# Start the first projections of the mixing and feed-forward blocks before their RMS norm is known, and reorder the opening loads

A Trainium2 kernel in raw Bass, reviewed for correctness before it was run.

## The reference

~~~python
import jax, jax.numpy as jnp
from jax import lax
import numpy as np
import math
import jax
import jax.numpy as jnp
D_MODEL = 1024
BATCH = 1
SEQ = 512
DEPTH = 1
LRU_WIDTH = D_MODEL * 5 // 4
LRU_HEADS = 10
LRU_HEAD_DIM = LRU_WIDTH // LRU_HEADS
LRU_C = 8.0
LRU_CONV = 4
POOL_WIDTH = D_MODEL
POOL_WINDOWS = (2, 4, 8, 16)
POOL_GROUPS = len(POOL_WINDOWS)
POOL_GROUP_DIM = POOL_WIDTH // POOL_GROUPS
N_BRANCHES = 2
IN_WIDTH = LRU_WIDTH + POOL_WIDTH + N_BRANCHES * D_MODEL
D_FF = D_MODEL * 11 // 4
FFN_CONV = 3
RMS_EPS = 1e-6
def rms_norm(x, g):
    x32 = x.astype(jnp.float32)
    y = x32 * lax.rsqrt(jnp.mean(x32 * x32, axis=-1, keepdims=True) + RMS_EPS)
    return (y * g.astype(jnp.float32)).astype(x.dtype)
def depthwise_conv(x, w, b, left):
    k_width = w.shape[0]
    s = x.shape[1]
    xp = jnp.pad(x, ((0, 0), (left, k_width - 1 - left), (0, 0)))
    y = b
    for k in range(k_width):
        y = y + w[k] * xp[:, k:k + s]
    return y
def block_diag(x, w, b):
    bsz, s, _ = x.shape
    h, i, j = w.shape
    y = jnp.einsum('bshi,hij->bshj', x.reshape(bsz, s, h, i), w)
    return y.reshape(bsz, s, h * j) + b
def _lin_combine(left, right):
    a_l, b_l = left
    a_r, b_r = right
    return a_l * a_r, a_r * b_l + b_r
def rglru_direction(xc, wa, ba, wx, bx, lam, reverse):
    x32 = xc.astype(jnp.float32)
    r = jax.nn.sigmoid(block_diag(xc, wa, ba).astype(jnp.float32))
    i = jax.nn.sigmoid(block_diag(xc, wx, bx).astype(jnp.float32))
    log_a = -LRU_C * r * jax.nn.softplus(-lam.astype(jnp.float32))
    a = jnp.exp(log_a)
    b_in = jnp.sqrt(-jnp.expm1(2.0 * log_a)) * (i * x32)
    _, h = lax.associative_scan(_lin_combine, (a, b_in), axis=1, reverse=reverse)
    return h
def multiscale_pool(u):
    bsz, s, width = u.shape
    u32 = u.astype(jnp.float32)
    csum = jnp.concatenate([jnp.zeros((bsz, 1, width), jnp.float32),
                            jnp.cumsum(u32, axis=1)], axis=1)
    t = jnp.arange(s)
    outs = []
    for g, w in enumerate(POOL_WINDOWS):
        sl = slice(g * POOL_GROUP_DIM, (g + 1) * POOL_GROUP_DIM)
        cg = csum[..., sl]
        lo = jnp.clip(t - w // 2, 0, s - 1)
        hi = jnp.clip(t + w // 2 - 1, 0, s - 1)
        win_sum = jnp.take(cg, hi + 1, axis=1) - jnp.take(cg, lo, axis=1)
        count = (hi - lo + 1).astype(jnp.float32)[None, :, None]
        outs.append(win_sum / count - u32[..., sl])
    return jnp.concatenate(outs, axis=-1).astype(u.dtype)
def first_inputs(seed: int = 0) -> dict:
    key = jax.random.key(seed)
    ks = jax.random.split(key, 32)
    f32 = jnp.float32
    L = DEPTH
    def nrm(k, shape, scale):
        return jax.random.normal(k, shape, f32) * scale
    def gain(k, shape):
        return 1.0 + 0.05 * jax.random.normal(k, shape, f32)
    def lru_lambda(k):
        u = jax.random.uniform(k, (L, LRU_WIDTH), f32, 0.9, 0.999)
        s = u ** (1.0 / LRU_C)
        return jnp.log(s) - jnp.log1p(-s)
    return {
        "x": jax.random.normal(ks[0], (BATCH, SEQ, D_MODEL), f32),
        "g_mix": gain(ks[1], (L, D_MODEL)),
        "w_in": nrm(ks[2], (L, D_MODEL, IN_WIDTH), D_MODEL ** -0.5),
        "b_gate": nrm(ks[3], (L, N_BRANCHES * D_MODEL), 0.01),
        "conv_a_w": nrm(ks[4], (L, LRU_CONV, LRU_WIDTH), LRU_CONV ** -0.5),
        "conv_a_b": nrm(ks[5], (L, LRU_WIDTH), 0.01),
        "wa_f": nrm(ks[6], (L, LRU_HEADS, LRU_HEAD_DIM, LRU_HEAD_DIM), LRU_HEAD_DIM ** -0.5),
        "ba_f": nrm(ks[7], (L, LRU_WIDTH), 0.01),
        "wx_f": nrm(ks[8], (L, LRU_HEADS, LRU_HEAD_DIM, LRU_HEAD_DIM), LRU_HEAD_DIM ** -0.5),
        "bx_f": nrm(ks[9], (L, LRU_WIDTH), 0.01),
        "lam_f": lru_lambda(ks[10]),
        "wa_b": nrm(ks[11], (L, LRU_HEADS, LRU_HEAD_DIM, LRU_HEAD_DIM), LRU_HEAD_DIM ** -0.5),
        "ba_b": nrm(ks[12], (L, LRU_WIDTH), 0.01),
        "wx_b": nrm(ks[13], (L, LRU_HEADS, LRU_HEAD_DIM, LRU_HEAD_DIM), LRU_HEAD_DIM ** -0.5),
        "bx_b": nrm(ks[14], (L, LRU_WIDTH), 0.01),
        "lam_b": lru_lambda(ks[15]),
        "w_pool": nrm(ks[16], (L, POOL_GROUPS, POOL_GROUP_DIM, POOL_GROUP_DIM), POOL_GROUP_DIM ** -0.5),
        "b_pool": nrm(ks[17], (L, POOL_WIDTH), 0.01),
        "pool_scale": gain(ks[18], (L, POOL_WIDTH)),
        "p_a": nrm(ks[19], (L, LRU_WIDTH, D_MODEL), LRU_WIDTH ** -0.5),
        "p_b": nrm(ks[20], (L, POOL_WIDTH, D_MODEL), POOL_WIDTH ** -0.5),
        "w_out": nrm(ks[21], (L, D_MODEL, D_MODEL), D_MODEL ** -0.5),
        "g_ffn": gain(ks[22], (L, D_MODEL)),
        "w_up": nrm(ks[23], (L, D_MODEL, 2 * D_FF), D_MODEL ** -0.5),
        "conv_f_w": nrm(ks[24], (L, FFN_CONV, 2 * D_FF), FFN_CONV ** -0.5),
        "conv_f_b": nrm(ks[25], (L, 2 * D_FF), 0.01),
        "w_down": nrm(ks[26], (L, D_FF, D_MODEL), D_FF ** -0.5),
        "g_final": gain(ks[27], (D_MODEL,)),
    }
def first_block(x, g_mix, w_in, b_gate, conv_a_w, conv_a_b, wa_f, ba_f, wx_f, bx_f, lam_f,
              wa_b, ba_b, wx_b, bx_b, lam_b, w_pool, b_pool, pool_scale, p_a, p_b, w_out,
              g_ffn, w_up, conv_f_w, conv_f_b, w_down, g_final):
    for l in range(DEPTH):
        h = rms_norm(x, g_mix[l])
        proj = h @ w_in[l]
        u_a = proj[..., :LRU_WIDTH]
        u_b = proj[..., LRU_WIDTH:LRU_WIDTH + POOL_WIDTH]
        gate_logits = proj[..., LRU_WIDTH + POOL_WIDTH:] + b_gate[l]
        xa = depthwise_conv(u_a, conv_a_w[l], conv_a_b[l], LRU_CONV // 2)
        h_fwd = rglru_direction(xa, wa_f[l], ba_f[l], wx_f[l], bx_f[l], lam_f[l], False)
        h_bwd = rglru_direction(xa, wa_b[l], ba_b[l], wx_b[l], bx_b[l], lam_b[l], True)
        y_a = (h_fwd + h_bwd).astype(x.dtype) @ p_a[l]
        pooled = multiscale_pool(u_b)
        y_b = (block_diag(pooled, w_pool[l], b_pool[l]) * pool_scale[l]) @ p_b[l]
        gates = jax.nn.sigmoid(gate_logits.astype(jnp.float32)).astype(x.dtype)
        merged = gates[..., :D_MODEL] * y_a + gates[..., D_MODEL:] * y_b
        x = x + merged @ w_out[l]
        h = rms_norm(x, g_ffn[l])
        up = depthwise_conv(h @ w_up[l], conv_f_w[l], conv_f_b[l], FFN_CONV // 2)
        act = jax.nn.gelu(up[..., :D_FF], approximate=True) * up[..., D_FF:]
        x = x + act @ w_down[l]
    return rms_norm(x, g_final)
SSM_WIDTH = 512
SSM_GROUP = 16
SSM_GROUPS = SSM_WIDTH // SSM_GROUP
SSM_STATE = 64
ATT_HEADS = 8
ATT_HEAD_DIM = 64
ATT_WIDTH = ATT_HEADS * ATT_HEAD_DIM
KV_LATENT = 128
IDX_HEADS = 4
IDX_HEAD_DIM = 64
TOPK_MAX = 256
Q_BLOCK = 128
FFN_HIDDEN = ((-(-8 * D_MODEL // 3) + 255) // 256) * 256
IN_SIZES = (SSM_WIDTH, ATT_WIDTH, KV_LATENT, IDX_HEADS * IDX_HEAD_DIM, IDX_HEAD_DIM, IDX_HEADS, D_MODEL, D_MODEL)
D_IN = sum(IN_SIZES)
EPS = 1e-6
def rms_norm_2(x, g):
    xf = x.astype(jnp.float32)
    y = xf * lax.rsqrt(jnp.mean(xf * xf, axis=-1, keepdims=True) + EPS)
    return (y * g.astype(jnp.float32)).astype(x.dtype)
def split_cols(z, sizes):
    offs = []
    o = 0
    for s in sizes[:-1]:
        o += s
        offs.append(o)
    return jnp.split(z, offs, axis=-1)
def s5_branch(xs, a_re, a_im, log_dt, b_re, b_im, c_re, c_im, d_skip, w_glu, b_glu):
    bsz, seq, _ = xs.shape
    xg = xs.reshape(bsz, seq, SSM_GROUPS, SSM_GROUP)
    dt = jnp.exp(log_dt)[:, None]
    mag = jnp.exp(a_re * dt)
    ang = a_im * dt
    lb_re = mag * jnp.cos(ang)
    lb_im = mag * jnp.sin(ang)
    den = a_re * a_re + a_im * a_im
    coef_re = ((lb_re - 1.0) * a_re + lb_im * a_im) / den
    coef_im = (lb_im * a_re - (lb_re - 1.0) * a_im) / den
    bb_re = coef_re[..., None] * b_re - coef_im[..., None] * b_im
    bb_im = coef_re[..., None] * b_im + coef_im[..., None] * b_re
    bu_re = jnp.einsum('blgc,gpc->blgp', xg, bb_re)
    bu_im = jnp.einsum('blgc,gpc->blgp', xg, bb_im)
    ar = jnp.broadcast_to(lb_re, bu_re.shape)
    ai = jnp.broadcast_to(lb_im, bu_im.shape)
    def combine(e1, e2):
        a1r, a1i, b1r, b1i = e1
        a2r, a2i, b2r, b2i = e2
        nar = a1r * a2r - a1i * a2i
        nai = a1r * a2i + a1i * a2r
        nbr = a2r * b1r - a2i * b1i + b2r
        nbi = a2r * b1i + a2i * b1r + b2i
        return (nar, nai, nbr, nbi)
    _, _, s_re, s_im = lax.associative_scan(combine, (ar, ai, bu_re, bu_im), axis=1)
    y = jnp.einsum('blgp,gcp->blgc', s_re, c_re) - jnp.einsum('blgp,gcp->blgc', s_im, c_im)
    y = y.reshape(bsz, seq, SSM_WIDTH) + d_skip * xs
    y = jax.nn.gelu(y)
    z = y @ w_glu + b_glu
    val, gate = jnp.split(z, 2, axis=-1)
    return val * jax.nn.sigmoid(gate)
def dsa_branch(q, c_kv, q_idx, k_idx, w_idx, w_uk, w_uv):
    bsz, seq = q.shape[0], q.shape[1]
    topk = min(TOPK_MAX, seq // 4)
    nblk = seq // Q_BLOCK
    q_lat = jnp.einsum('blhd,chd->blhc', q, w_uk) * (ATT_HEAD_DIM ** -0.5)
    w_idx = w_idx * (IDX_HEADS ** -0.5)
    q_idx = q_idx * (IDX_HEAD_DIM ** -0.5)
    def to_blocks(t):
        return jnp.moveaxis(t.reshape((bsz, nblk, Q_BLOCK) + t.shape[2:]), 1, 0)
    key_pos = jnp.arange(seq)
    def one_block(args):
        blk, ql, qi, wi = args
        q_pos = blk * Q_BLOCK + jnp.arange(Q_BLOCK)
        rel = jax.nn.relu(jnp.einsum('bqhd,bkd->bqhk', qi, k_idx).astype(jnp.float32))
        iscore = jnp.einsum('bqhk,bqh->bqk', rel, wi.astype(jnp.float32))
        causal = key_pos[None, :] <= q_pos[:, None]
        iscore = jnp.where(causal[None], iscore, -jnp.inf)
        _, sel = lax.top_k(iscore, topk)
        valid = sel <= q_pos[None, :, None]
        c_sel = jax.vmap(lambda cb, ib: cb[ib])(c_kv, sel)
        logits = jnp.einsum('bqhc,bqkc->bhqk', ql, c_sel).astype(jnp.float32)
        logits = jnp.where(valid[:, None], logits, -jnp.inf)
        p = jax.nn.softmax(logits, axis=-1).astype(c_sel.dtype)
        return jnp.einsum('bhqk,bqkc->bqhc', p, c_sel)
    o = lax.map(one_block, (jnp.arange(nblk), to_blocks(q_lat), to_blocks(q_idx), to_blocks(w_idx)))
    o = jnp.moveaxis(o, 0, 1).reshape(bsz, seq, ATT_HEADS, KV_LATENT)
    out = jnp.einsum('blhc,chd->blhd', o, w_uv)
    return out.reshape(bsz, seq, ATT_WIDTH)
def second_inputs(seed: int = 0) -> dict:
    key = jax.random.key(seed)
    ks = jax.random.split(key, 27)
    f32 = jnp.float32
    def nrm(k, shape, s):
        return jax.random.normal(k, shape, f32) * s
    def gain(k, shape):
        return 1.0 + 0.05 * jax.random.normal(k, shape, f32)
    G, P, Cg = SSM_GROUPS, SSM_STATE, SSM_GROUP
    a_im0 = jnp.broadcast_to(jnp.pi * jnp.arange(P, dtype=f32), (DEPTH, G, P))
    return {
        'x': nrm(ks[0], (BATCH, SEQ, D_MODEL), 1.0),
        'c': nrm(ks[1], (BATCH, D_MODEL), 1.0),
        'w_mod': nrm(ks[2], (DEPTH, D_MODEL, 6 * D_MODEL), 0.5 * D_MODEL ** -0.5),
        'b_mod': nrm(ks[3], (DEPTH, 6 * D_MODEL), 0.01),
        'norm1_g': gain(ks[4], (DEPTH, D_MODEL)),
        'w_in': nrm(ks[5], (DEPTH, D_MODEL, D_IN), D_MODEL ** -0.5),
        'ssm_a_re': -0.5 + nrm(ks[6], (DEPTH, G, P), 0.01),
        'ssm_a_im': a_im0 + nrm(ks[7], (DEPTH, G, P), 0.01),
        'ssm_log_dt': jax.random.uniform(ks[8], (DEPTH, G), f32, math.log(1e-3), math.log(1e-1)),
        'ssm_b_re': nrm(ks[9], (DEPTH, G, P, Cg), (2 * Cg) ** -0.5),
        'ssm_b_im': nrm(ks[10], (DEPTH, G, P, Cg), (2 * Cg) ** -0.5),
        'ssm_c_re': nrm(ks[11], (DEPTH, G, Cg, P), (2 * P) ** -0.5),
        'ssm_c_im': nrm(ks[12], (DEPTH, G, Cg, P), (2 * P) ** -0.5),
        'ssm_d': nrm(ks[13], (DEPTH, SSM_WIDTH), 1.0),
        'w_ssm_glu': nrm(ks[14], (DEPTH, SSM_WIDTH, 2 * D_MODEL), SSM_WIDTH ** -0.5),
        'b_ssm_glu': nrm(ks[15], (DEPTH, 2 * D_MODEL), 0.01),
        'kv_norm_g': gain(ks[16], (DEPTH, KV_LATENT)),
        'idx_k_norm_g': gain(ks[17], (DEPTH, IDX_HEAD_DIM)),
        'w_uk': nrm(ks[18], (DEPTH, KV_LATENT, ATT_HEADS, ATT_HEAD_DIM), KV_LATENT ** -0.5),
        'w_uv': nrm(ks[19], (DEPTH, KV_LATENT, ATT_HEADS, ATT_HEAD_DIM), KV_LATENT ** -0.5),
        'w_attn_proj': nrm(ks[20], (DEPTH, ATT_WIDTH, D_MODEL), ATT_WIDTH ** -0.5),
        'w_out': nrm(ks[21], (DEPTH, D_MODEL, D_MODEL), D_MODEL ** -0.5),
        'norm2_g': gain(ks[22], (DEPTH, D_MODEL)),
        'w_ffn_gate': nrm(ks[23], (DEPTH, D_MODEL, FFN_HIDDEN), D_MODEL ** -0.5),
        'w_ffn_up': nrm(ks[24], (DEPTH, D_MODEL, FFN_HIDDEN), D_MODEL ** -0.5),
        'w_ffn_down': nrm(ks[25], (DEPTH, FFN_HIDDEN, D_MODEL), FFN_HIDDEN ** -0.5),
        'final_g': gain(ks[26], (D_MODEL,)),
    }
def second_block(x, c, w_mod, b_mod, norm1_g, w_in, ssm_a_re, ssm_a_im, ssm_log_dt, ssm_b_re, ssm_b_im, ssm_c_re, ssm_c_im, ssm_d, w_ssm_glu, b_ssm_glu, kv_norm_g, idx_k_norm_g, w_uk, w_uv, w_attn_proj, w_out, norm2_g, w_ffn_gate, w_ffn_up, w_ffn_down, final_g):
    bsz, seq, _ = x.shape
    h = x
    cond = jax.nn.silu(c)
    for layer in range(DEPTH):
        mod = cond @ w_mod[layer] + b_mod[layer]
        shift1, scale1, gate1, shift2, scale2, gate2 = jnp.split(mod[:, None, :], 6, axis=-1)
        u = rms_norm_2(h, norm1_g[layer]) * (1.0 + scale1) + shift1
        xs, q, ckv, qi, ki, wi, ga, gb = split_cols(u @ w_in[layer], IN_SIZES)
        y_ssm = s5_branch(xs, ssm_a_re[layer], ssm_a_im[layer], ssm_log_dt[layer], ssm_b_re[layer], ssm_b_im[layer], ssm_c_re[layer], ssm_c_im[layer], ssm_d[layer], w_ssm_glu[layer], b_ssm_glu[layer])
        y_att = dsa_branch(q.reshape(bsz, seq, ATT_HEADS, ATT_HEAD_DIM), rms_norm_2(ckv, kv_norm_g[layer]), qi.reshape(bsz, seq, IDX_HEADS, IDX_HEAD_DIM), rms_norm_2(ki, idx_k_norm_g[layer]), wi, w_uk[layer], w_uv[layer]) @ w_attn_proj[layer]
        merged = jax.nn.sigmoid(ga) * y_ssm + jax.nn.sigmoid(gb) * y_att
        h = h + gate1 * (merged @ w_out[layer])
        u2 = rms_norm_2(h, norm2_g[layer]) * (1.0 + scale2) + shift2
        ffn = (jax.nn.silu(u2 @ w_ffn_gate[layer]) * (u2 @ w_ffn_up[layer])) @ w_ffn_down[layer]
        h = h + gate2 * ffn
    return rms_norm_2(h, final_g)
def setup_inputs(seed=0):
    out = dict(first_inputs(seed))
    for name, value in second_inputs(seed + 1).items():
        if name != "x":
            out[name + "_2"] = value
    return out
def reference(
    x, g_mix, w_in, b_gate, conv_a_w, conv_a_b, wa_f, ba_f, wx_f, bx_f, lam_f, wa_b, ba_b, wx_b,
    bx_b, lam_b, w_pool, b_pool, pool_scale, p_a, p_b, w_out, g_ffn, w_up, conv_f_w, conv_f_b,
    w_down, g_final, c_2, w_mod_2, b_mod_2, norm1_g_2, w_in_2, ssm_a_re_2, ssm_a_im_2,
    ssm_log_dt_2, ssm_b_re_2, ssm_b_im_2, ssm_c_re_2, ssm_c_im_2, ssm_d_2, w_ssm_glu_2,
    b_ssm_glu_2, kv_norm_g_2, idx_k_norm_g_2, w_uk_2, w_uv_2, w_attn_proj_2, w_out_2, norm2_g_2,
    w_ffn_gate_2, w_ffn_up_2, w_ffn_down_2, final_g_2,
):
    x = first_block(
        x, g_mix, w_in, b_gate, conv_a_w, conv_a_b, wa_f, ba_f, wx_f, bx_f, lam_f, wa_b, ba_b,
        wx_b, bx_b, lam_b, w_pool, b_pool, pool_scale, p_a, p_b, w_out, g_ffn, w_up, conv_f_w,
        conv_f_b, w_down, g_final,
    )
    return second_block(
        x, c_2, w_mod_2, b_mod_2, norm1_g_2, w_in_2, ssm_a_re_2, ssm_a_im_2, ssm_log_dt_2,
        ssm_b_re_2, ssm_b_im_2, ssm_c_re_2, ssm_c_im_2, ssm_d_2, w_ssm_glu_2, b_ssm_glu_2,
        kv_norm_g_2, idx_k_norm_g_2, w_uk_2, w_uv_2, w_attn_proj_2, w_out_2, norm2_g_2,
        w_ffn_gate_2, w_ffn_up_2, w_ffn_down_2, final_g_2,
    )
_drawn_inputs = setup_inputs
def setup_inputs(seed=0):
    import zlib
    import numpy as np
    out = dict(_drawn_inputs(seed))
    spreads = {}
    factors = {'b_gate': 8.0,
     'ba_f': 8.0,
     'bx_f': 8.0,
     'ba_b': 8.0,
     'bx_b': 8.0,
     'b_pool': 8.0,
     'conv_f_b': 7.528,
     'b_mod_2': 5.779,
     'norm1_g_2': 8.0,
     'ssm_a_re_2': 64.0,
     'ssm_a_im_2': 64.0,
     'ssm_log_dt_2': 64.0,
     'ssm_b_re_2': 64.0,
     'ssm_b_im_2': 64.0,
     'ssm_c_re_2': 64.0,
     'ssm_c_im_2': 64.0,
     'b_ssm_glu_2': 46.898,
     'kv_norm_g_2': 8.0,
     'idx_k_norm_g_2': 8.0,
     'norm2_g_2': 3.892}
    for name, (base, spread) in spreads.items():
        noise = np.random.default_rng([zlib.crc32(name.encode()), seed]).standard_normal(out[name].shape)
        drawn = base * np.exp(spread * noise) if base else spread * noise
        out[name] = jnp.asarray(drawn.astype(out[name].dtype))
    for name, factor in factors.items():
        out[name] = (out[name] * factor).astype(out[name].dtype)
    return out
~~~

## The kernel before

This version passed the check below.

Parts that the change does not touch are left out, as marked.

~~~python
from itertools import chain
from contextlib import ExitStack
import numpy as np
import concourse.bass as bass
from concourse import mybir
F32 = mybir.dt.float32
F32R = mybir.dt.float32r
ALU = mybir.AluOpType
ACT = mybir.ActivationFunctionType
AX_X = mybir.AxisListType.X
S = 512
UB = 8
NRAW = 3
NHL = 3
LOOK = 2
NBLK = 1976
NUNIT = NBLK // UB
EPS = 1e-6
GATE_STOPS = (1, 3, 5)
S5_LATE = 1
FILL = (0.95, 0.5, 1.2)
S5_PACE = (1.1, 1.55)
UP_STEPS = (1, 1, 0, 1, 0, 1) + (0, 1) * 8
GATES_A = (0, 1, 1, 1, 1, 1, 1, 1, 0, 0, 0)
SHARE = (2, 2, 2, 2, 4, 4, 2, 2, 2, 2, 0)
GLU_ON = ("dve", "dve")
NORM_LO = ("dve", "dve")
NORM_HI = ("act", "act")
YS_ON = ("act", "pool")
MERGE_HI = "act"
FFN2_HI = "act"
NEG = -3.0e38
BIG = 1.0e30
VECS = [
    ("g_mix", 8), ("b_gate", 16), ("conv_a_w", 40), ("conv_a_b", 10),
    ("ba_f", 10), ("bx_f", 10), ("ba_b", 10), ("bx_b", 10), ("lam_f", 10), ("lam_b", 10),
    ("b_pool", 8), ("pool_scale", 8), ("g_ffn", 8), ("conv_f_w", 132), ("conv_f_b", 44),
    ("g_final", 8), ("c_2", 8), ("b_mod_2", 48), ("norm1_g_2", 8), ("ssm_a_re_2", 16),
    ("ssm_a_im_2", 16), ("ssm_log_dt_2", 16), ("ssm_d_2", 4), ("b_ssm_glu_2", 16),
    ("kv_norm_g_2", 1), ("idx_k_norm_g_2", 1), ("norm2_g_2", 8), ("final_g_2", 8),
]
VOFF = {}
NV = 0
for _n, _c in VECS:
    VOFF[_n] = NV
    NV += _c
class Engine:
    def __init__(self, eng, sem):
        self.eng, self.sem, self.n, self.seen = eng, sem, 0, {}
    def wait(self, *marks):
        for m in marks:
            if m is None:
                continue
            if isinstance(m, list):
                self.wait(*m)
                continue
            sem, value = m
            if self.seen.get(id(sem), 0) < value:
                self.seen[id(sem)] = value
                self.eng.wait_ge(sem, value)
    def mark(self, ins):
        self.n += 1
        ins.then_inc(self.sem, 1)
        return (self.sem, self.n)
    def op(self, fn, *args, w=(), **kw):
        self.wait(*w)
        return self.mark(fn(*args, **kw))
    def now(self):
        return (self.sem, self.n) if self.n else None
class Banks:
    def __init__(self, aps):
# ... lines 72 to 77 left out
class Bank:
    def __init__(self, pool, ap, old):
        self.pool, self.ap, self.old, self.made = pool, ap, old, None
    def give(self, *marks):
        self.pool.free.append((self.ap, list(marks)))
class Places:
    def __init__(self, nc, base, n):
# ... lines 85 to 97 left out
    def run(self, n):
        have = dict(self.free)
        start = next(i for i in sorted(have) if all(i + k in have for k in range(n)))
        old = [m for k in range(n) for m in have[start + k]]
        self.free = [(i, m) for i, m in self.free if not start <= i < start + n]
# ... lines 103 to 107 left out
class Place:
# ... lines 109 to 112 left out
    def give(self, *marks):
        for k in range(self.n):
            self.pool.free.append((self.i + k, list(marks)))
class Pair:
    def __init__(self, pool, two=None):
        self.hi, self.lo = two or (pool.take(), pool.take())
        self.hi_made = self.lo_made = None
    def give(self, *marks):
        self.hi.give(*marks)
        self.lo.give(*marks)
def build(nc, x_d, w_d, mod_d, vec_d, cst_d, inv_d, ssm_d, uk_d, spill_d, tab_d, out_d, plan):
    V, A, T, P = nc.vector, nc.scalar, nc.tensor, nc.gpsimd
    TT, TS, STT, SCAN = V.tensor_tensor, V.tensor_scalar, V.scalar_tensor_tensor, V.tensor_tensor_scan
    with ExitStack() as top:
        def sb(name, shape, dt=F32):
            return top.enter_context(nc.sbuf_tensor(name, shape, dt))
        def sem(name):
            return top.enter_context(nc.semaphore(name))
        pe = Engine(T, sem("s_pe"))
        dve = Engine(V, sem("s_dve"))
        act = Engine(A, sem("s_act"))
        pool = Engine(P, sem("s_pool"))
# ... lines 135 to 144 left out
        banks_t = [top.enter_context(nc.psum_tensor(f"ps{i}", [128, S], F32)) for i in range(8)]
# ... lines 146 to 157 left out
        take = places.take
        def vc(name, j=0, n=1):
            o = VOFF[name] + j
            return vec[:, o:o + n]
# ... lines 162 to 168 left out
        unit_done = {}
        def load_unit(u):
            if u >= NUNIT:
                return
            if u >= NRAW:
                sp.wait(unit_split[u - NRAW])
            nc.sync.dma_start(raw[:, u % NRAW, :], w_d[u]).then_inc(s_raw[u % NRAW], 16)
        def split_unit(u):
            if u >= NUNIT or u in unit_split:
                return
# ... lines 179 to 185 left out
        def split_ahead():
            u = -(-len(plan) // UB)
            for k in range(u, u + NHL):
                if k < NHL or k - NHL in unit_done:
                    split_unit(k)
        def block(b, p, out, start, stop, mark):
            u, j = divmod(len(plan), UB)
            if j == 0:
                for a in range(LOOK + 1):
                    split_unit(u + a)
                pe.wait(unit_split[u])
            plan.append(b)
            c = slice(128 * j, 128 * j + 128)
            wh, wl = whi[:, u % NHL, c], wlo[:, u % NHL, c]
            pe.wait(p.hi_made)
            T.matmul(out, wh, p.hi.r, start=start, stop=False)
            T.matmul(out, wl, p.hi.r, start=False, stop=False)
            pe.wait(p.lo_made)
            mm = T.matmul(out, wh, p.lo.r, start=False, stop=stop)
            if j == UB - 1 or mark:
                m = pe.mark(mm)
                if j == UB - 1:
                    unit_done[u] = m
                return m
        def group(blocks, pairs):
            bank = banks.take()
            pe.wait(*bank.old)
            n = len(blocks)
            for i, (b, p) in enumerate(zip(blocks, pairs)):
                m = block(b, p, bank.ap, i == 0, i == n - 1, i == n - 1)
            bank.made = m
            return bank
        def groups(lists, pairs):
            bs = [banks.take() for _ in lists]
            n = len(pairs)
            for i, p in enumerate(pairs):
                for b, l in zip(bs, lists):
                    if i == 0:
                        pe.wait(*b.old)
                    b.made = block(l[i], p, b.ap, i == 0, i == n - 1, i == n - 1)
            return bs
        def kblocks(name, m, nk):
            return [(name, k, m) for k in range(nk)]
        ready = {}
        def ahead(keys, pairs):
            for k, b in zip(keys, groups([kblocks(n, m, len(pairs)) for n, m in keys], pairs)):
                ready[k] = b
        def tile(name, m, nk, pairs):
            if (name, m) in ready:
                return ready.pop((name, m))
            return group(kblocks(name, m, nk), pairs)
        def split(src, made, lo_on="pool", hi_on="act", two=None):
            p = Pair(places, two)
            if hi_on == "act":
                p.hi_made = act.op(A.activation, p.hi.r, src, ACT.Copy, w=[made, *p.hi.old])
            else:
                p.hi_made = d(V.tensor_copy, p.hi.r, src, w=[made, *p.hi.old])
            e, f = (pool, P.tensor_tensor) if lo_on == "pool" else (dve, TT)
            p.lo_made = e.op(f, p.lo.r, src, p.hi.r.bitcast(F32), ALU.subtract,
                             w=[p.hi_made, *p.lo.old])
            return p
        class Norm:
            def __init__(self):
                self.acc, self.m = None, None
            def add(self, ap, made, scale=1.0, last=False):
# ... lines 251 to 254 left out
                if self.acc is None:
                    self.acc, self.m = q, a
                else:
                    self.m = d(TT, self.acc.ap, self.acc.ap, q.ap, ALU.add, w=[a, self.m])
                    q.give(self.m)
        def col_sums(norms, rows=128):
            b = banks.take()
            pe.wait(*b.old, *[n.m for n in norms], ones_m)
            for i, n in enumerate(norms):
                for t in range(4):
                    c = 4 * i + t
                    mm = T.matmul(b.ap[:, c:c + 1], n.acc.ap[0:rows, 128 * t:128 * t + 128],
                                  ones[0:rows, 0:1], start=True, stop=True)
            b.made = pe.mark(mm)
            for n in norms:
                n.acc.give(b.made)
            return b
        def rows_of(cols, made):
            f = take()
            m = d(TT, f.ap.rearrange("p (t n) -> p t n", t=4),
                  ident.unsqueeze(1).broadcast_to([128, 4, 128]),
                  cols.unsqueeze(2).broadcast_to([128, 4, 128]), ALU.mult, w=[made, *f.old])
            b = banks.take()
            pe.wait(*b.old, m)
            b.made = pe.mark(T.matmul(b.ap, ones, f.ap, start=True, stop=True))
            f.give(b.made)
            return b
        def inv_rms_steps(n, width, rows=128):
            b = col_sums([n], rows)
            r = sc(4)
            m = act.op(A.activation, r, b.ap[:, 0:4], ACT.Sqrt, bias=EPS, scale=1.0 / width,
                       w=[b.made])
            b.give(m)
            yield
            m = d(V.reciprocal, r, r, w=[m])
            f = take()
            m = d(TT, f.ap.rearrange("p (t n) -> p t n", t=4),
                  ident.unsqueeze(1).broadcast_to([128, 4, 128]),
                  r.unsqueeze(2).broadcast_to([128, 4, 128]), ALU.mult, w=[m, *f.old])
            yield
            b = banks.take()
            pe.wait(*b.old, m)
            b.made = pe.mark(T.matmul(b.ap, ones, f.ap, start=True, stop=True))
            f.give(b.made)
            return b
        def inv_rms(n, width, rows=128):
            b = col_sums([n], rows)
            r = sc(4)
            m = act.op(A.activation, r, b.ap[:, 0:4], ACT.Sqrt, bias=EPS, scale=1.0 / width,
                       w=[b.made])
            b.give(m)
            m = d(V.reciprocal, r, r, w=[m])
            return rows_of(r, m)
        def normed(xs, gain, bank, keys, shift=None):
            split_ahead()
            out = []
            row = places.row(16)
            for m in range(8):
                two = row[2 * m:2 * m + 2]
                f = take()
                a = d(STT, f.ap, xs[m].ap, gain(m), bank.ap, ALU.mult, ALU.mult,
                      w=[bank.made, xs[m].made, *f.old])
                if shift is None:
                    p = split(f.ap, a, lo_on=NORM_LO[m % 2], hi_on=NORM_HI[m % 2], two=two)
                else:
                    p = Pair(places, two)
                    p.hi_made = act.op(A.activation, p.hi.r, f.ap, ACT.Identity, bias=shift(m),
                                       w=[a, *p.hi.old])
                    p.lo_made = d(STT, p.lo.r, f.ap, shift(m), p.hi.r.bitcast(F32), ALU.add,
                                  ALU.subtract, w=[p.hi_made, *p.lo.old])
                f.give(p.lo_made)
                out.append(p)
            bank.give(a)
            ahead(keys, out)
            return out
        x = [take() for _ in range(8)]
        for m in range(8):
            (A if m < 4 else nc.sync).dma_start(x[m].ap, x_d[m]).then_inc(s_x[m], 16)
            x[m].made = (s_x[m], 16)
        P.dma_start(vec[:, :], vec_d).then_inc(s_vec, 16)
        P.dma_start(cst[:, 0, :], cst_d[0]).then_inc(s_cst, 16)
        P.dma_start(cst[:, 2, :], cst_d[1]).then_inc(s_cst, 16)
        vec_in, cst_in = (s_vec, 16), (s_cst, 32)
        inv_p = places.run(4)
        inv = inv_p.ap.rearrange("p (g n) -> p g n", g=4)
        for u in range(NRAW):
            load_unit(u)
        nc.sync.dma_start(inv, inv_d).then_inc(s_inv, 16)
        ones_m = d(V.memset, ones, 1.0)
        nrm = Norm()
        for m in range(8):
            nrm.add(x[m].ap, x[m].made, last=m == 7)
        dve.wait(vec_in, cst_in)
        act.wait(vec_in, cst_in)
        pe.wait(cst_in)
        rs = inv_rms(nrm, 1024)
        t0, t1, t2, t3 = sc(20), sc(20), sc(20), sc(20)
        half8, neg8 = sc(20), sc(20)
        lam = vc("lam_f", 0, 20)
        sp_m = d(TS, t0, lam, -1.0, None, ALU.mult)
        sp_m = d(TT, t0, t0, lam, ALU.min, w=[sp_m])
        sp_m = act.op(A.activation, t1, t0, ACT.Exp, w=[sp_m])
        h = normed(x, lambda m: vc("g_mix", m), rs,
                   [("w_in", 0), ("w_in", 10), ("w_in", 1), ("w_in", 11)])
        m = d(TS, t2, t1, 2.0, None, ALU.add, w=[sp_m])
        m = d(V.reciprocal, t2, t2, w=[m])
        m = d(TT, t1, t1, t2, ALU.mult, w=[m])
        m = d(TT, t2, t1, t1, ALU.mult, w=[m])
        m = d(V.memset, t3, 1.0 / 19.0, w=[m])
        for k in (17, 15, 13, 11, 9, 7, 5, 3, 1):
            m = d(TT, t3, t3, t2, ALU.mult, w=[m])
            m = d(TS, t3, t3, 1.0 / k, None, ALU.add, w=[m])
        m = d(TT, t3, t3, t1, ALU.mult, w=[m])
        m = d(TS, t2, lam, -1.0, 0.0, ALU.mult, ALU.max, w=[m])
        m = d(STT, t3, t3, 2.0, t2, ALU.mult, ALU.add, w=[m])
        m = d(TS, half8, t3, 4.0, None, ALU.mult, w=[m])
        c8_m = d(TS, neg8, t3, -8.0, None, ALU.mult, w=[m])
        def lru_in(i):
            b = tile("w_in", i, 8, h)
            xa = take()
            a = act.op(A.activation, xa.ap, b.ap, ACT.Identity, bias=vc("conv_a_b", i),
                       scale=vc("conv_a_w", 20 + i), w=[b.made, *xa.old])
            for k, (o, s) in ((0, (slice(2, S), slice(0, S - 2))),
                              (1, (slice(1, S), slice(0, S - 1))),
                              (3, (slice(0, S - 1), slice(1, S)))):
                a = d(STT, xa.ap[:, o], b.ap[:, s], vc("conv_a_w", 10 * k + i), xa.ap[:, o],
                      ALU.mult, ALU.add, w=[a])
            b.give(a)
            xa.made = a
            return i, xa, split(xa.ap, a, lo_on="dve", hi_on="dve")
        def lru_gates(i, xa, p):
            gb = [group([(n, i, i)], [p]) for n in ("wa_f", "wa_b", "wx_f", "wx_b")]
            p.give(gb[-1].made)
            rr, ii, th = [], [], []
            for lst, b, n in ((rr, gb[0], "ba_f"), (rr, gb[1], "ba_b"), (ii, gb[2], "bx_f"),
                              (ii, gb[3], "bx_b")):
                f = take()
                f.made = act.op(A.activation, f.ap, b.ap, ACT.Sigmoid, bias=vc(n, i),
                                w=[b.made, *f.old])
                b.give(f.made)
                lst.append(f)
            for k in range(2):
                f = take()
                c = slice(10 * k + i, 10 * k + i + 1)
                f.made = act.op(A.activation, f.ap, rr[k].ap, ACT.Tanh, scale=half8[:, c],
                                w=[rr[k].made, c8_m, *f.old])
                th.append(f)
                ii[k].made = d(TT, ii[k].ap, ii[k].ap, xa.ap, ALU.mult, w=[ii[k].made, xa.made])
            xa.give(ii[1].made, p.lo_made)
            for k in range(2):
                c = slice(10 * k + i, 10 * k + i + 1)
# ... lines 406 to 422 left out
            th[1].give(a)
            hs = split(th[0].ap, a, lo_on="dve", hi_on="dve")
            th[0].give(hs.lo_made)
            return hs
        def pool_tile(t):
            w = (2, 4, 8, 16)[t // 2]
            b = tile("w_in", 10 + t, 8, h)
            pl = places.run(4)
            f0, f1, f2 = (pl.ap[:, 600 * k:600 * k + S + 16] for k in range(3))
            z = d(V.memset, f0, 0.0, w=[*pl.old])
            u = act.op(A.activation, f0[:, w // 2:w // 2 + S], b.ap, ACT.Copy, w=[b.made, z])
            b.give(u)
            prev, n, made, k, step = f0, S + w - 1, u, 1, 0
# ... lines 436 to 438 left out
                made = d(TT, o[:, 0:n], prev[:, 0:n], prev[:, k:k + n], ALU.add, w=[made])
                prev, k, step = o, 2 * k, step + 1
            made = d(TT, prev[:, 0:S], prev[:, 0:S], inv[:, t // 2, :], ALU.mult,
                     w=[made, (s_inv, 16)])
            made = d(TT, prev[:, 0:S], prev[:, 0:S], f0[:, w // 2:w // 2 + S], ALU.subtract,
                     w=[made])
            p = split(prev[:, 0:S], made, lo_on="dve", hi_on="dve")
            pl.give(p.lo_made)
            return p
        def pool_mix(t):
            g = t // 2
            b = group([("w_pool", 2 * g + k, t) for k in range(2)], pooled[2 * g:2 * g + 2])
            f = take()
            a = d(TS, f.ap, b.ap, vc("b_pool", t), vc("pool_scale", t), ALU.add, ALU.mult,
                  w=[b.made, *f.old])
            b.give(a)
            if t % 2:
                for q in pooled[2 * g:2 * g + 2]:
                    q.give(b.made)
            p = split(f.ap, a, lo_on="dve", hi_on="dve")
            f.give(p.lo_made)
            return p
        def branch_b(m):
            bg = group(kblocks("w_in", 26 + m, 8), h)
            f = take()
            f.made = act.op(A.activation, f.ap, bg.ap, ACT.Sigmoid, bias=vc("b_gate", 8 + m),
                            w=[bg.made, *f.old])
            bg.give(f.made)
            by = group(kblocks("p_b", m, 8), yb)
            f.made = d(TT, f.ap, by.ap, f.ap, ALU.mult, w=[f.made, by.made])
            by.give(f.made)
            return f
        def gate_a(m):
            bg = group(kblocks("w_in", 18 + m, 8), h)
            f = take()
            f.made = act.op(A.activation, f.ap, bg.ap, ACT.Sigmoid, bias=vc("b_gate", m),
                            w=[bg.made, *f.old])
            bg.give(f.made)
            return f
        hs, pooled, yb, tb, ga = [], [], [], [], []
        work = [lambda t=t: pooled.append(pool_tile(t)) for t in range(8)]
        work += [lambda t=t: yb.append(pool_mix(t)) for t in range(8)]
        work += [lambda m=m: tb.append(branch_b(m)) for m in range(8)]
        for m in range(8):
            x[m].give(*[e.now() for e in (act, dve)])
        todo = None
        for i in range(11):
            n = SHARE[i]
            for _ in range(GATES_A[i]):
                ga.append(gate_a(len(ga)))
            if n == 2 and len(work) > 8:
                work.pop(0)()
                n -= 1
            nxt = lru_in(i) if i < 10 else None
            for _ in range(n // 2):
                work.pop(0)()
            if todo is not None:
                hs.append(lru_gates(*todo))
            for _ in range(n - n // 2):
                work.pop(0)()
            todo = nxt
        assert not work
        for p in yb:
            p.give(pe.now())
        inv_p.give(dve.now())
        mag = sc(16)
        pc = [sc(16) for _ in range(9)]
# ... lines 506 to 509 left out
        def s5_constants():
            are, aim = vc("ssm_a_re_2", 0, 16), vc("ssm_a_im_2", 0, 16)
            dt, ang, k_, r_, lre, lim, den, ta, tb_, cre, cim = (sc(16) for _ in range(11))
            m = act.op(A.activation, dt, vc("ssm_log_dt_2", 0, 16), ACT.Exp)
            yield
            m = d(TT, ang, are, dt, ALU.mult, w=[m])
# ... lines 516 to 521 left out
            p3 = 2 * np.pi - p1 - p2
            m = d(TS, k_, ang, float(1.0 / (2 * np.pi)), magic, ALU.mult, ALU.add, w=[m])
            m = d(TS, k_, k_, -magic, None, ALU.add, w=[m])
            m = d(STT, r_, k_, -p1, ang, ALU.mult, ALU.add, w=[m])
            m = d(STT, r_, k_, -p2, r_, ALU.mult, ALU.add, w=[m])
            m = d(STT, r_, k_, -p3, r_, ALU.mult, ALU.add, w=[m])
            m = d(TS, r_, r_, 3.1415925, -3.1415925, ALU.min, ALU.max, w=[m])
            m = d(TS, k_, r_, -1.0, None, ALU.mult, w=[m])
            m = d(TT, k_, k_, r_, ALU.min, w=[m])
            m = d(TS, k_, k_, float(np.pi / 2), None, ALU.add, w=[m])
            yield
            s1 = act.op(A.activation, ps[0], r_, ACT.Sin, w=[m])
# ... lines 534 to 536 left out
            m = d(TT, lim, mag, ps[0], ALU.mult, w=[m])
            m = d(TS, lre, lre, -1.0, None, ALU.add, w=[m])
            m = d(TT, den, are, are, ALU.mult, w=[m])
            m = d(TT, ta, aim, aim, ALU.mult, w=[m])
# ... lines 541 to 562 left out
            ctab, stab = tab[:, 0], tab[:, 1]
            dve.wait(*tabp.old)
            m = d(V.memset, ctab[:, :, 0:1], 1.0, w=[m])
            m = d(V.memset, stab[:, :, 0:1], 0.0, w=[m])
            tf, t2f = take(), take()
            tv = tf.ap.rearrange("p (s n) -> p s n", s=16)
            t2v = t2f.ap.rearrange("p (s n) -> p s n", s=16)
            dve.wait(*tf.old, *t2f.old)
            for l in range(5):
                n = 1 << l
# ... lines 573 to 582 left out
            for s in range(16):
                old = [*b.old] if s == 0 else [(s_tw, 16 * s)]
                tc, ts = b.ap[:, 0:S], b.ap[:, S:2 * S]
                a = d(V.tensor_copy, tc[:, 0:32], ctab[:, s], w=[m, *old])
                b2 = d(V.tensor_copy, ts[:, 0:32], stab[:, s])
                for l in range(5, 9):
                    n = 1 << l
                    lo_, hi_ = slice(0, n), slice(n, 2 * n)
                    pcl, psl = pc[l][:, s:s + 1], ps[l][:, s:s + 1]
                    m1 = d(TS, q1.ap[:, lo_], ts[:, lo_], psl, None, ALU.mult, w=[a, b2])
                    m2 = d(TS, q2.ap[:, lo_], tc[:, lo_], psl, None, ALU.mult)
                    a = d(STT, tc[:, hi_], tc[:, lo_], pcl, q1.ap[:, lo_], ALU.mult,
                          ALU.subtract, w=[m1])
# ... lines 596 to 598 left out
                sp.wait(a, b2)
                nc.sync.dma_start(tab_d[s], b.ap).then_inc(s_tw, 16)
            b.give((s_tw, 16 * 16))
            for f in (tf, t2f, tabp):
                f.give(b2)
        def s5_b():
            tf, t2f = take(), take()
            tv = tf.ap.rearrange("p (s n) -> p s n", s=16)
            t2v = t2f.ap.rearrange("p (s n) -> p s n", s=16)
            dve.wait(*tf.old, *t2f.old)
            cre, cim, m = s5c["coef"]
            bre, bim = ssm[:, 0], ssm[:, 1]
# ... lines 611 to 615 left out
            m = d(TT, bim, bim, tv, ALU.add, w=[m])
            m = d(TS, ssm[:, 3], ssm[:, 3], -1.0, None, ALU.mult, w=[m])
            tf.give(m)
            t2f.give(m)
            yield
            for c in range(2):
                b = banks.take()
                pe.wait(*b.old, m)
                for j in range(4):
                    mm = T.transpose(b.ap[:, 128 * j:128 * j + 128],
                                     ssm[:, c, 4 * j:4 * j + 4, :].rearrange("p s n -> p (s n)"),
                                     ident)
                a = act.op(A.activation, bt[:, c].rearrange("p j n -> p (j n)"), b.ap,
                           ACT.Copy, w=[pe.mark(mm), *(s5p.old if c == 0 else [])])
                b.give(a)
            s5c["bt"] = a
            yield
        consts = s5_constants()
        merged = []
        x = []
        for m in range(8):
            f = ga[m] if m < len(ga) else gate_a(m)
            by = group(kblocks("p_a", m, 10), hs)
            a = d(TT, f.ap, by.ap, f.ap, ALU.mult, w=[f.made, by.made])
            by.give(a)
            a = d(TT, f.ap, f.ap, tb[m].ap, ALU.add, w=[a])
            tb[m].give(a)
            p = split(f.ap, a, lo_on="dve", hi_on="dve")
            f.give(p.lo_made)
            merged.append(p)
            next(consts)
            q = take()
            sp.wait(*q.old)
            nc.sync.dma_start(q.ap, x_d[m]).then_inc(s_x[m], 16)
            q.made = (s_x[m], 32)
            x.append(q)
        for p in hs + h:
            p.give(pe.now())
        nrm = Norm()
        for m in range(8):
            b = group(kblocks("w_out", m, 8), merged)
            x[m].made = d(TT, x[m].ap, x[m].ap, b.ap, ALU.add, w=[b.made, x[m].made])
            b.give(x[m].made)
            nrm.add(x[m].ap, x[m].made, last=m == 7)
        for p in merged:
            p.give(pe.now())
        cond = sc(8)
        mod = sc(48)
        mod_used = {}
        mring, macc = places.run(4), places.run(2)
        mod_n, mod_asked = [0], [0]
        def load_mod(u):
            if u < 48 and u == mod_asked[0]:
                mod_asked[0] += 1
                sp.wait(*(mring.old if u < 2 else [mod_used[u - 2]]))
                nc.sync.dma_start(mring.ap[:, 1024 * (u % 2):1024 * (u % 2) + 1024],
                                  mod_d[u]).then_inc(s_mod[u % 2], 16)
        def next_mod():
            u = mod_n[0]
            if u == 48:
                return
            mod_n[0] += 1
            j, k = divmod(u, 8)
            r, c = mring.ap[:, 1024 * (u % 2):1024 * (u % 2) + 1024], cond[:, k:k + 1]
            landed = (s_mod[u % 2], 16 * (u // 2 + 1))
            if k == 0:
                mod_used[u] = d(TS, macc.ap, r, c, None, ALU.mult,
                                w=[landed, cond_m, macc.old if j == 0 else mod_summed[j - 1]])
            else:
                mod_used[u] = d(STT, macc.ap, r, c, macc.ap, ALU.mult, ALU.add,
                                w=[landed, mod_used[u - 1]])
            if k == 7:
                mod_todo.append(j)
        def sum_mod():
            if mod_todo:
                j = mod_todo.pop()
                pe.wait(mod_used[8 * j + 7])
                for q in range(8):
                    mm = T.matmul(misc[:, 8 * j + q:8 * j + q + 1],
                                  macc.ap[:, 128 * q:128 * q + 128], ones[:, 0:1],
                                  start=True, stop=True)
                mod_summed[j] = pe.mark(mm)
        def mod_step():
            if mod_todo:
                sum_mod()
            next_mod()
        mod_todo, mod_summed = [], {}
        load_mod(0)
        load_mod(1)
        rs = inv_rms(nrm, 1024)
        h = normed(x, lambda m: vc("g_ffn", m), rs,
                   [("w_up", 0), ("w_up", 22), ("w_up", 1), ("w_up", 23)])
        cond_m = act.op(A.activation, cond, vc("c_2", 0, 8), ACT.Silu)
        def up_tile(j):
            load_mod(mod_n[0])
            b = tile("w_up", j, 8, h)
            f = take()
            a = act.op(A.activation, f.ap, b.ap, ACT.Identity, bias=vc("conv_f_b", j),
                       scale=vc("conv_f_w", 44 + j), w=[b.made, *f.old])
            a = d(STT, f.ap[:, 1:S], b.ap[:, 0:S - 1], vc("conv_f_w", j), f.ap[:, 1:S], ALU.mult,
                  ALU.add, w=[a])
            a = d(STT, f.ap[:, 0:S - 1], b.ap[:, 1:S], vc("conv_f_w", 88 + j),
                  f.ap[:, 0:S - 1], ALU.mult, ALU.add, w=[a])
            b.give(a)
            f.made = a
            return f
        acts, late = [], []
        def glu_1(g, v):
            g.made = act.op(A.activation, g.ap, g.ap, ACT.Gelu_apprx_tanh, w=[g.made])
            a = d(TT, g.ap, g.ap, v.ap, ALU.mult, w=[g.made, v.made])
            v.give(a)
            p = split(g.ap, a, lo_on=GLU_ON[1], hi_on=GLU_ON[0])
            g.give(p.lo_made)
            acts.append(p)
        for j in range(22):
            g = up_tile(j)
            if late:
                glu_1(*late.pop())
            mod_step()
            v = up_tile(22 + j)
            mod_step()
            late.append((g, v))
            for _ in range(UP_STEPS[j]):
                next(consts, None)
        glu_1(*late.pop())
        for p in h:
            p.give(pe.now())
        s5p = places.run(6)
        ssm = s5p.ap[:, 0:2048].rearrange("p (c s n) -> p c s n", c=4, s=16)
# ... lines 745 to 747 left out
        sp.wait(*s5p.old, *ukp.old)
        dve.wait(*s5p.old)
        nc.sync.dma_start(ssm, ssm_d).then_inc(s_ssm, 16)
        nc.sync.dma_start(uk, uk_d).then_inc(s_ssm, 16)
        ssm_in = (s_ssm, 32)
        gs1, gs2 = sc(8), sc(8)
        s5_b_steps = s5_b()
        nrm, nrm_g = Norm(), Norm()
        for m in range(8):
            load_mod(mod_n[0])
            b = group(kblocks("w_down", m, 22), acts)
            x[m].made = d(TT, x[m].ap, x[m].ap, b.ap, ALU.add, w=[b.made, x[m].made])
            b.give(x[m].made)
            nrm_g.add(x[m].ap, x[m].made, scale=vc("g_final", m))
            nrm.add(x[m].ap, x[m].made, last=m == 7)
            if m < 4:
                mod_step()
            if m == 4:
                sum_mod()
                mring.give(mod_used[47])
                macc.give(mod_summed[5])
                mod_m = d(TT, mod, misc[:, 0:48], vc("b_mod_2", 0, 48), ALU.add, w=[mod_summed[5]])
                banks.free.append((misc[:, :], [mod_m]))
                gs_m = d(STT, gs1, mod[:, 8:16], 1.0, vc("norm1_g_2", 0, 8), ALU.add, ALU.mult,
                         w=[mod_m])
                gs_m = d(TT, gs1, gs1, vc("g_final", 0, 8), ALU.mult, w=[gs_m])
                gs2_m = d(STT, gs2, mod[:, 32:40], 1.0, vc("norm2_g_2", 0, 8), ALU.add, ALU.mult,
                          w=[mod_m])
            if m < 3:
                next(consts, None)
                next(consts, None)
            if m > 3:
                next(s5_b_steps, None)
        for p in acts:
            p.give(pe.now())
        for _ in chain(consts, s5_b_steps):
            pass
        b = col_sums([nrm, nrm_g])
        r1, r2 = sc(4), sc(4)
        m = act.op(A.activation, r1, b.ap[:, 0:4], ACT.Sqrt, bias=EPS, scale=1.0 / 1024,
# ... lines 788 to 794 left out
        m = d(TT, r2, r2, r1, ALU.mult, w=[m])
        rs = rows_of(r2, m)
        dve.wait(gs_m)
        u = normed(x, lambda m: gs1[:, m:m + 1], rs, [("w_in_2", m) for m in range(4)],
                   shift=lambda m: mod[:, m:m + 1])
        rs = rows_of(r1, m1)
        for m in range(8):
            x[m].made = d(STT, x[m].ap, x[m].ap, vc("g_final", m), rs.ap, ALU.mult, ALU.mult,
                          w=[rs.made, x[m].made])
        rs.give(x[7].made)
        xs = []
        for j in range(4):
            b = tile("w_in_2", j, 8, u)
            f = take()
            f.made = act.op(A.activation, f.ap, b.ap, ACT.Copy, w=[b.made, *f.old])
            b.give(f.made)
            xs.append(f)
# ... lines 812 to 814 left out
        def tables_load(s):
            if s < 16:
                sp.wait(tab_used[s - 3] if s > 2 else tbuf.old,
                        (s_tw, 16 * (s + 1)))
                nc.sync.dma_start(tbuf.ap[:, 2 * S * (s % 3):2 * S * (s % 3 + 1)],
# ... lines 820 to 903 left out
        def dsa():
# ... lines 905 to 926 left out
            sp.wait(ki_m, wi_m, mm)
            nc.sync.dma_start(kw.ap[64:128], kw.ap[0:64]).then_inc(s_ki, 16)
            ki_m = (s_ki, 16)
            yield
# ... lines 931 to 939 left out
            for t in (3, 2, 1):
# ... lines 941 to 964 left out
                cur = scr.ap[:, 0:kmax]
                dve.wait(*wk.old, *e1.old)
                for rnd in range(16):
                    am = d(V.max, m8, cur, w=[am])
# ... lines 969 to 1141 left out
        def reload(k):
            f = take()
            sp.wait((s_sp[k], 16), *f.old)
            nc.sync.dma_start(f.ap, spill_d[k]).then_inc(s_sp[k], 16)
            f.made = (s_sp[k], 32)
            return f
# ... lines 1148 to 1201 left out
        rs = inv_rms(nrm, 1024)
        dve.wait(gs2_m)
        h = normed(x, lambda m: gs2[:, m:m + 1], rs,
                   [("w_ffn_gate_2", 0), ("w_ffn_up_2", 0), ("w_ffn_gate_2", 1),
# ... lines 1206 to 1230 left out
        for k in range(16):
            nc.sync.wait_ge(s_sp[k], 32)
        nc.sync.wait_ge(s_out, 16 * 8)
        assert len(plan) == NBLK, len(plan)
def schedule(dsa, s5, gates, glu):
# ... lines 1236 to 1319 left out
SHAPES = {"x": (8, 128, S), "w": (NUNIT, 128, UB * 128), "mod": (48, 128, 1024),
          "vec": (128, NV), "cst": (2, 128, 128), "inv": (128, 4, S), "ssm": (128, 4, 16, 32),
          "uk": (128, 2, 512)}
def program(nc):
    aps = [nc.dram_tensor(f"in_{n}", s, F32, kind="ExternalInput").ap() for n, s in SHAPES.items()]
    out = nc.dram_tensor("out_t", (8, 128, S), F32, kind="ExternalOutput").ap()
    spill = nc.dram_tensor("spill", (16, 128, S), F32, kind="Internal").ap()
    plan = []
    tab = nc.dram_tensor("tab", (16, 128, 2 * S), F32, kind="Internal").ap()
# ... lines 1329 to 1340 left out
~~~

## The change

The first four output tiles of `w_in` and of `w_up` no longer wait for the norm. `raised` splits `x * gain` into high and low parts, and `early` runs those matmuls while the inverse RMS is computed between contraction steps. Because that factor is one number per token, each finished PSUM tile is multiplied by it afterwards. `normed` then builds the usual pairs from an SBUF copy of the factor and runs two more tiles ahead; `vec`, `x` and the first weight units are also loaded in a new order.

~~~diff
--- before.py
+++ after.py
@@ -28,8 +28,9 @@
 NORM_HI = ("act", "act")
 YS_ON = ("act", "pool")
 MERGE_HI = "act"
 FFN2_HI = "act"
+EARLY = (3, 5)
 NEG = -3.0e38
 BIG = 1.0e30
 VECS = [
     ("g_mix", 8), ("b_gate", 16), ("conv_a_w", 40), ("conv_a_b", 10),
@@ -295,8 +296,9 @@
             b = banks.take()
             pe.wait(*b.old, m)
             b.made = pe.mark(T.matmul(b.ap, ones, f.ap, start=True, stop=True))
             f.give(b.made)
+            n.rs = b
             return b
         def inv_rms(n, width, rows=128):
             b = col_sums([n], rows)
             r = sc(4)
@@ -304,8 +306,36 @@
                        w=[b.made])
             b.give(m)
             m = d(V.reciprocal, r, r, w=[m])
             return rows_of(r, m)
+        def raised(x, gain):
+            f = take()
+            a = d(TS, f.ap, x.ap, gain, None, ALU.mult, w=[x.made, *f.old])
+            p = split(f.ap, a, lo_on="dve")
+            f.give(p.lo_made)
+            return p
+        def early(keys, pairs, n):
+            bs = [banks.take() for _ in keys]
+            steps = inv_rms_steps(n, 1024)
+            for k, p in enumerate(pairs):
+                for b, (name, m) in zip(bs, keys):
+                    if k == 0:
+                        pe.wait(*b.old)
+                    b.made = block((name, k, m), p, b.ap, k == 0, k == 7, k == 7)
+                if k == EARLY[0]:
+                    next(steps)
+                    next(steps)
+                if k == EARLY[1]:
+                    rs = next(steps, None) or n.rs
+            q = take()
+            q.made = act.op(A.activation, q.ap, rs.ap, ACT.Copy, w=[rs.made, *q.old])
+            rs.give(q.made)
+            for key, b in zip(keys, bs):
+                b.made = d(TT, b.ap, b.ap, q.ap, ALU.mult, w=[b.made, q.made])
+                ready[key] = b
+            for p in pairs:
+                p.give(bs[-1].made, pe.now())
+            return q
         def normed(xs, gain, bank, keys, shift=None):
             split_ahead()
             out = []
             row = places.row(16)
@@ -327,36 +357,41 @@
             bank.give(a)
             ahead(keys, out)
             return out
         x = [take() for _ in range(8)]
+        nc.sync.dma_start(vec[:, :], vec_d).then_inc(s_vec, 16)
         for m in range(8):
-            (A if m < 4 else nc.sync).dma_start(x[m].ap, x_d[m]).then_inc(s_x[m], 16)
+            (nc.sync if m % 2 else A).dma_start(x[m].ap, x_d[m]).then_inc(s_x[m], 16)
             x[m].made = (s_x[m], 16)
-        P.dma_start(vec[:, :], vec_d).then_inc(s_vec, 16)
+            if m in (1, 5):
+                load_unit(m // 4)
         P.dma_start(cst[:, 0, :], cst_d[0]).then_inc(s_cst, 16)
         P.dma_start(cst[:, 2, :], cst_d[1]).then_inc(s_cst, 16)
         vec_in, cst_in = (s_vec, 16), (s_cst, 32)
         inv_p = places.run(4)
         inv = inv_p.ap.rearrange("p (g n) -> p g n", g=4)
-        for u in range(NRAW):
-            load_unit(u)
+        load_unit(2)
         nc.sync.dma_start(inv, inv_d).then_inc(s_inv, 16)
         ones_m = d(V.memset, ones, 1.0)
         nrm = Norm()
+        dve.wait(vec_in)
+        xg = []
         for m in range(8):
+            xg.append(raised(x[m], vc("g_mix", m)))
             nrm.add(x[m].ap, x[m].made, last=m == 7)
-        dve.wait(vec_in, cst_in)
+            if m in (0, 4):
+                split_unit(m // 4)
+        dve.wait(cst_in)
         act.wait(vec_in, cst_in)
         pe.wait(cst_in)
-        rs = inv_rms(nrm, 1024)
+        rs = early([("w_in", 0), ("w_in", 10), ("w_in", 1), ("w_in", 11)], xg, nrm)
         t0, t1, t2, t3 = sc(20), sc(20), sc(20), sc(20)
         half8, neg8 = sc(20), sc(20)
         lam = vc("lam_f", 0, 20)
         sp_m = d(TS, t0, lam, -1.0, None, ALU.mult)
         sp_m = d(TT, t0, t0, lam, ALU.min, w=[sp_m])
         sp_m = act.op(A.activation, t1, t0, ACT.Exp, w=[sp_m])
-        h = normed(x, lambda m: vc("g_mix", m), rs,
-                   [("w_in", 0), ("w_in", 10), ("w_in", 1), ("w_in", 11)])
+        h = normed(x, lambda m: vc("g_mix", m), rs, [("w_in", 12), ("w_in", 18)])
         m = d(TS, t2, t1, 2.0, None, ALU.add, w=[sp_m])
         m = d(V.reciprocal, t2, t2, w=[m])
         m = d(TT, t1, t1, t2, ALU.mult, w=[m])
         m = d(TT, t2, t1, t1, ALU.mult, w=[m])
@@ -468,9 +503,9 @@
             f.made = d(TT, f.ap, by.ap, f.ap, ALU.mult, w=[f.made, by.made])
             by.give(f.made)
             return f
         def gate_a(m):
-            bg = group(kblocks("w_in", 18 + m, 8), h)
+            bg = tile("w_in", 18 + m, 8, h)
             f = take()
             f.made = act.op(A.activation, f.ap, bg.ap, ACT.Sigmoid, bias=vc("b_gate", m),
                             w=[bg.made, *f.old])
             bg.give(f.made)
@@ -650,14 +685,15 @@
             q.made = (s_x[m], 32)
             x.append(q)
         for p in hs + h:
             p.give(pe.now())
-        nrm = Norm()
+        nrm, xg = Norm(), []
         for m in range(8):
             b = group(kblocks("w_out", m, 8), merged)
             x[m].made = d(TT, x[m].ap, x[m].ap, b.ap, ALU.add, w=[b.made, x[m].made])
             b.give(x[m].made)
             nrm.add(x[m].ap, x[m].made, last=m == 7)
+            xg.append(raised(x[m], vc("g_ffn", m)))
         for p in merged:
             p.give(pe.now())
         cond = sc(8)
         mod = sc(48)
@@ -701,11 +737,10 @@
             next_mod()
         mod_todo, mod_summed = [], {}
         load_mod(0)
         load_mod(1)
-        rs = inv_rms(nrm, 1024)
-        h = normed(x, lambda m: vc("g_ffn", m), rs,
-                   [("w_up", 0), ("w_up", 22), ("w_up", 1), ("w_up", 23)])
+        rs = early([("w_up", 0), ("w_up", 22), ("w_up", 1), ("w_up", 23)], xg, nrm)
+        h = normed(x, lambda m: vc("g_ffn", m), rs, [("w_up", 2), ("w_up", 24)])
         cond_m = act.op(A.activation, cond, vc("c_2", 0, 8), ACT.Silu)
         def up_tile(j):
             load_mod(mod_n[0])
             b = tile("w_up", j, 8, h)
~~~

## The check

The check is the build for the chip, then a run in the instruction-level simulator with its race detector on. The run must end, and the outputs must be finite and agree with the reference within bounds. The ways it can end:

A. it passes
B. a data race: two accesses to the same memory (SBUF, PSUM or DRAM) that nothing orders, a PSUM bank conflict among them
C. a semaphore race: a wait that different increments can meet, or an increment or clear that is not ordered with a wait and can change what the wait sees
D. deadlock or hang: instructions wait on each other for ever, whether the build finds the cycle, the simulator stops, or the run times out
E. NaN or inf turns up in an output or on the way
F. wrong values: finite, but they differ from the reference by more than the check allows
G. a read of memory that was never written or still holds another tile's data, or an access out of bounds
H. the build refuses the kernel: no space, an operand or instruction that the hardware rules do not allow, or a check of the builder such as low-precision accumulation
I. the chip stops the program with an error

## The review, before the run

**Algebra.** Rows are features and columns are tokens, and the factor depends on the token alone. So `W^T(x*g)*rs` equals `W^T(x*g*rs)`. Convolution, bias and sigmoid are applied after `b.made = d(TT, b.ap, b.ap, q.ap, ALU.mult, ...)`. The three-product split keeps the same relative error, so only rounding moves.

**Generator.** `inv_rms_steps` yields twice. At `k == 3` two `next` calls issue column sums, square root, reciprocal and diagonal product. At `k == 5` the third call ends the generator, `next(steps, None)` gives None, and `or n.rs` supplies the bank set just before the return.

**PSUM banks.** `misc` is held back until the modulation is summed, which leaves seven banks.
- `early` holds four, plus one for column sums, which is given back before one is taken for the row broadcast. The peak is five.
- After `rs.give(q.made)`, `normed` takes two more, so six stay in `ready`.
- In phase 1, trip 0 consumes `w_in` 10, 0 and 11. Trip 1 consumes 18, 12 and 1 before `lru_gates` takes four banks.
- In phase 2, `up_tile` consumes 0, 22, 1, 23, 2 and 24 in order.
- The norm's matmuls go to other banks, so their start flags cannot clear the four open groups.

**PSUM ordering.** The in-place multiply waits for the tile's last matmul mark and for `q.made`. It has one PSUM input and an fp32 output, which the Trainium skill's PSUM page allows for VectorE. Consumers wait on the updated `b.made`. DVE reads in `lru_in` and `up_tile` also wait for the ACT result, which itself waited for the multiply.

**SBUF reuse.**
- In `raised`, `f` is given back on `p.lo_made`, which follows the ACT read through `hi_made`.
- The pairs are given with `bs[-1].made, pe.now()`. That PE mark is the last `k == 7` block, so all pair reads are covered.
- `q` is written by ACT and read only by DVE. `bank.give(a)` uses the DVE mark of the last read of it, and Place has the `ap`, `made` and `give` that `normed` needs.
- `x` is still released on ACT and DVE marks.

**Loads and semaphores.** `load_unit(m // 4)` at `m` 1 and 5 issues units 0 and 1, and unit 2 follows. `split_unit` of 0 and 1 comes later in program order. A later raw reload waits for its slot's `unit_split`. `dve.wait(vec_in)` precedes the first gain read; `cst` is waited for before `early`. Each `s_x[m]` still takes 16 and then 32.

**Weight plan.** `early` adds 32 blocks and `normed` adds 16, where `normed` alone added 32. The extra tiles are popped from `ready`, and `gate_a` now uses `tile`. The total stays 1976, with no block issued twice. During `early`, `block` splits unit u+2 into the slot of u-1, whose `unit_done` is already set.

**Deadlock.** Visible waits name marks already issued, and each engine runs in program order. PE waits for the norm at `k == 3`, but that work needs only `x`, DVE, ACT and `ones`.

**Places.** In phase 1, about 32 temporary slots are used and the pairs return before `row(16)`. In phase 2, `merged` 16, `x` 8 and `xg` 16 plus a few temporaries stay below the later peak: 44 for `acts`, 16 for `h` and 8 for `x`, plus rings.

**Least trust.** `xg` is held while `mring` and `macc` take `places.run(4)` and `places.run(2)`, so slot positions shift. A later `run`, or `row` if it needs contiguous slots, could find no gap and stop the build. The bodies of `row` and `take` are not shown. The old `hs` and `h` give back 36 slots before `xg` starts to fill, so a gap is likely but not proven.

**Numerics.** The index top-k could flip on a near tie. The rounding change is of the size already tolerated.

Chances: A 79%, B 4%, C 1%, D 2%, E 1%, F 4%, G 1%, H 7%, I 1%.

Forecast: A.

## The result

The version passed the check.

## Which parts matter

Each of these was run through the same check:

- the change without its part at lines 331 to 341 (from `for m in range(8):`) of the kernel before: passed the check
- the change without its part at lines 345 to 358 (from `for m in range(8):`) of the kernel before: passed the check

## Why

**The algebra.** Rows are features and columns are tokens, so the inverse RMS is one number per column. Multiplying the finished tile by it, `b.made = d(TT, b.ap, b.ap, q.ap, ALU.mult, w=[b.made, q.made])`, gives what the pre-normed input gave, up to rounding. Convolution weights, biases and activations come after this multiply. A scale varying along the features would not have commuted with the matmul.

**Open accumulation groups.** `early` takes one bank per key, so four groups stay open while the norm's matmuls run between their steps. `col_sums` and the row broadcast take other banks. The Trainium skill's PSUM page says a start flag clears the written bits of the whole bank on the quadrants it touches. In a shared bank, the `start=True` matmuls of `col_sums` would therefore, by that page, have made an open group overwrite its partial sum on the columns they do not write.

**The scaled tile's mark.** The multiply waits for the group's last PE mark and for `q.made`. Its own mark then replaces `b.made`. The consumers of the scaled tiles, `lru_in`, `pool_tile` and `up_tile`, read the bank first through an ACT instruction with `b.made` in `w`. Had `b.made` stayed the PE mark, that mark alone would not have ordered ACT's read after DVE's write. The copy `q` also keeps the multiply at one PSUM input; the same page says VectorE reads a second one as zeros.

**Reuse of pairs and factor.** The pairs are given with `p.give(bs[-1].made, pe.now())`. The first mark is by then the DVE multiply; the second is the last `k == 7` matmul, which follows every read of the pairs. `q` has only DVE readers, and `bank.give(a)` carries the mark of the last one.

**The generator.** Two `next` calls at `k == 3` use up both yields. The third, at `k == 5`, finishes it, and `next(steps, None)` drops the returned bank. The added `n.rs = b` supplies it. Without that line the lookup `n.rs` would fail, since `Norm.__init__` sets only `acc` and `m`, and the build would stop there.

**Banks and block count.** With `misc` held, seven banks appear to be in circulation; the set-up lines are left out.
- `early` peaks at five, and six tiles sit in `ready` after `normed`.
- In phase 1, trip 0 takes `w_in` 10, 0 and 11. Trip 1 takes 18, 12 and 1 before `lru_gates` asks for four banks.
- `w_in` 18 is found only because `gate_a` now calls `tile`. With `group` there, its eight blocks would be issued twice. The plan would need 1984 blocks against `NBLK = 1976`, the build would stop, and one bank would stay held.

**Weights.** `block` splits unit u+2 into the slot of u-1, whose `unit_done` was set on that unit's last block. The early `split_unit` calls for units 0 and 1 come after their loads in program order.

**The runs.** With the old opening loads (lines 331 to 341) the kernel passed, so the new compute does not rest on the new load order. With the old phase 1 start (lines 345 to 358) it also passed, so `early` in the feed-forward phase stands without its use in phase 1. Neither part repairs the other.

**Not settled.** The broken variants described here are not run. No run removes the feed-forward use alone. The pass shows that slots for `run` and `row` were found, but not how much room is left. How near the top-k selection came to a flip is not shown, and neither is any gain in time.

## On a chip

The skill's PSUM page says that two engines on one bank and quadrant at once raise a collision error and can get wrong data on silicon, so a chip run would test the same orderings under real timing. Nothing shown gives a chip result: speed, and whether ScalarE's table error leaves the top-k choices unchanged, remain open.

## The review in hindsight

The forecast was right. What decided it was counting where each early tile is consumed: the six banks in `ready` set against the order of `pool_tile`, `lru_in` and `gate_a`, together with the check that `gate_a` now uses `tile`. That closed both bank exhaustion and the block count of 1976. Following the generator through its three `next` calls closed the other likely build error.

It gave least trust to the gaps `places.run` needs, and said openly that its totals could not prove them, since `row` and `take` are left out. The pass settles that those slots exist.

One step was asserted rather than worked out: "The rounding change is of the size already tolerated." No number stands behind it. The split's relative error supports the direction, but the distance to a top-k flip was never estimated, and on this point the pass shows only that the outputs stayed within bounds.

## What to carry to other kernels

When a per-token scale is moved from before a matmul to after it, check that it does not vary along the contracted axis and that every bias, nonlinearity and operation that mixes tokens, such as a convolution, comes later. When PSUM is rescaled in place, every consumer must be ordered after the rescaling instruction, for instance by waiting for its mark instead of the last matmul's, with at most one PSUM input to that VectorE instruction. When other matmuls run between the steps of an open accumulation group, confirm they use other banks, because a start flag clears a whole bank's written bits on its quadrants. When tiles are computed ahead, count held banks to the trip that consumes each, and check that every consumer looks in the ready list.
